# A change to a kernel

A Trainium2 kernel in raw Bass. Each change is traced through the code before it is run; then its result is given, and at the end why.

## The inputs

From the reference program:

~~~python
D_MODEL = 1024
BATCH = 1
SEQ = 128
DEPTH = 2
DEC_BATCH = 1
DEC_SEQ = 512
PAST_LEN = 128
GRID_W = 64
NORM_EPS = 1e-6
M_HEADS = 4
M_DH = 128
M_W = M_HEADS * M_DH
M_CHUNK = 64
G_HEADS = 4
G_DH = 128
G_W = G_HEADS * G_DH
G_CHUNK = 64
CONV_K = 5
A_HEADS = 8
A_KV = 2
A_DH = 64
A_GROUP = A_HEADS // A_KV
A_QW = A_HEADS * A_DH
A_KW = A_KV * A_DH
WINDOW = 128
A_BLOCK = 128
W_LEN = A_BLOCK + 2 * WINDOW
A_SCALE = A_DH ** -0.5
ROPE_BASE = 10000.0
P_HEADS = 8
P_NKEYS = 128
P_EXPERTS = P_NKEYS * P_NKEYS
P_DQ = 256
P_TOPK = 16
P_TOKBLOCK = 128
IN_SPLITS = (M_W, M_W, M_W, 2 * M_HEADS, 2 * M_HEADS, M_W,
             3 * G_W, 2 * G_HEADS, 2 * G_HEADS, G_W,
             A_QW, A_KW, A_KW, 3 * D_MODEL)
N_IN = sum(IN_SPLITS)
kernel_name = "hybrid_mlstm_gdn_swa_peer_diffusion_step"
F32 = jnp.float32
~~~

The reference program's inputs, by name, type and shape:

~~~text
x_prompt: float32 [1, 128, 1024]
x_sample: float32 [1, 512, 1024]
state_mlstm_C: float32 [1, 2, 2, 4, 128, 128]
state_mlstm_n: float32 [1, 2, 2, 4, 128]
state_mlstm_m: float32 [1, 2, 2, 4]
state_gdn_S: float32 [1, 2, 2, 4, 128, 128]
cache_attn_k: float32 [1, 2, 128, 2, 64]
cache_attn_v: float32 [1, 2, 128, 2, 64]
c: float32 [1, 1024]
c_ctx: float32 [1024]
ada_w: float32 [2, 1024, 6144]
ada_b: float32 [2, 6144]
norm1_g: float32 [2, 1024]
norm2_g: float32 [2, 1024]
w_in: float32 [2, 1024, 7968]
m_ig_b: float32 [2, 2, 4]
m_fg_b: float32 [2, 2, 4]
m_norm_g: float32 [2, 512]
g_conv_w: float32 [2, 5, 1536]
g_A_log: float32 [2, 2, 4]
g_dt_bias: float32 [2, 2, 4]
g_norm_g: float32 [2, 128]
a_qnorm_g: float32 [2, 64]
a_knorm_g: float32 [2, 64]
a_sink: float32 [2, 8]
w_br_m: float32 [2, 512, 1024]
w_br_g: float32 [2, 512, 1024]
w_br_a: float32 [2, 512, 1024]
w_out: float32 [2, 1024, 1024]
p_wq: float32 [2, 1024, 2048]
p_keys: float32 [2, 8, 2, 128, 128]
p_u: float32 [2, 16384, 1024]
p_v: float32 [2, 16384, 1024]
~~~

## The kernel

This version passes the check below. Parts that the changes do not touch are left out, as marked.

~~~python
import itertools
import math
import numpy as np
import concourse.bass as bass
from concourse import mybir
from contextlib import ExitStack, contextmanager
P = 128
DM = 1024
KD = DM // P
DEPTH = 2
NT = 5
TOK = NT * P
NH = 4
DH = 128
EPS = 1e-6
O_MQ, O_MK, O_MV, O_MI, O_MO = 0, 512, 1024, 1536, 1552
# ... lines 17 to 69 left out
    before = np.where(col >= row, 0.0, -BIG)
    after = np.where(col <= row, 0.0, -BIG)
# ... lines 72 to 76 left out
def program(nc, A, outs, scratch):
# ... lines 78 to 87 left out
    V, S, G = nc.vector, nc.scalar, nc.gpsimd
# ... lines 89 to 93 left out
    with top:
        def sb(scope, name, shape, dt=f32):
            return scope.enter_context(nc.sbuf_tensor(name, shape, dt))
        def sem(name):
            s = stage_scope[-1].enter_context(nc.semaphore(name))
            stage_sems.append(s)
            return s
# ... lines 101 to 114 left out
        pb = [top.enter_context(nc.psum_tensor(f"pb{i}", [P, 512], f32)) for i in range(8)]
        x = sb(top, "x", [P, NT, DM])
        ident = sb(top, "identity", [P, P])[:, :]
# ... lines 118 to 124 left out
        v4 = lambda a: a.rearrange("p (h s) -> p h s", h=4)
        def dram_cols(w, l, o, n):
            return w[l, :, o:o + n].rearrange("(k p) n -> p k n", p=P)
        chain_sem, chain_at = {}, {}
        def chain(name, eng):
            if name not in chain_sem:
                chain_sem[name], chain_at[name] = sem(f"{name}_chain"), 0
            def link(ins):
                chain_at[name] += 1
                ins.then_inc(chain_sem[name], 1)
                eng.wait_ge(chain_sem[name], chain_at[name])
            return link
        with stage():
            s_con = sem("constants_in")
            s_x = sem("x_in")
            s_cd = sem("cond_in")
            s_sil = sem("cond_done")
            s_lb = sem("base_cleared")
            with nc.Block() as block:
                @block.sync
                def _(sp):
                    sp.dma_start(ident[:, :], A["consts"][:, COFF["ident"][0]:COFF["ident"][0] + P]).then_inc(s_con, 16)
# ... lines 147 to 160 left out
        hT = hS = con = ones = lev = levT = sel = yT = alpha = betar = cols = decbc = None
        def layer(l):
            nonlocal hT, hS, con, ones, lev, levT, sel, yT, alpha, betar, cols, decbc
            with stage():
                stage_modulation(l)
            with ExitStack() as mix:
# ... lines 167 to 170 left out
                hS = [sb(mix, f"hS_{n}", [P, KD, TOK], f32r) for n in ("hi", "lo")]
# ... lines 172 to 174 left out
                cols = sb(mix, "cols", [P, NT, 4, 16])
                decbc = sb(mix, "decbc", [P, NT, 16])
                for b, build in enumerate((stage_mlstm, stage_deltanet, stage_attention)):
                    yT[b] = sb(mix, f"yT{b}", [P, 4, TOK])
                    with stage():
                        build(l)
# ... lines 181 to 188 stand in the diff
            return last
        def stage_modulation(l):
            ada_in = [sem(f"ada_in{k}") for k in range(KD)]
            ada_b_in, ada_done, mod_done, mod_out, s_sq, s_ms, s_rt, s_rs = [sem("ada_" + n) for n in (
                "bias_in", "product", "mod_done", "mod_out", "squared", "mean_square", "root", "rstd")]
            NCH = 4
            with ExitStack() as st:
                W = sb(st, "adaW", [P, KD, NCH * 512])
# ... lines 197 to 200 left out
                rows = lambda n: slice(32 * n, 32 * n + 2)
                with nc.Block() as block:
                    @block.sync
                    def _(sp):
                        for k in range(KD):
# ... lines 206 to 249 left out
        def norm_first(l, h, AB, proj_sems, chunks, Wb, Ws, ahead):
            s_in, s_mul, s_h, s_tr, s_evA, s_evV, con_in = [sem("nrm_" + n) for n in ("in", "mul", "h", "tr", "evA", "evV", "con_in")]
            w_in, w_hi, w_lo = proj_sems[0], proj_sems[1], proj_sems[2]
            with nc.Block() as block:
                @block.sync
                def _(sp):
# ... lines 256 to 259 left out
                    sp.dma_start(Wb[0][:, :, :], dram_cols(w, l, o, CW)).then_inc(w_in[0], 16)
# ... lines 261 to 263 left out
                    sp.dma_start(Wb[1][:, :, :], dram_cols(w, l, o, CW)).then_inc(w_in[1], 16)
                    sp.wait_ge(con_in, 16)
                @block.gpsimd
                def _(pool):
                    ahead["gpsimd"](pool)
                    pool.wait_ge(w_hi, 1)
                    G.tensor_tensor(Ws[0][1][:, :, :], Wb[0][:, :, :], Ws[0][0][:, :, :], ALU.subtract).then_inc(w_lo, 1)
                @block.scalar
                def _(act):
                    act.wait_ge(w_in[0], 16)
                    S.activation(Ws[0][0][:, :, :], Wb[0][:, :, :], ACT.Copy).then_inc(w_hi, 1)
                    for t in range(NT):
                        for j in range(2):
                            act.wait_ge(s_tr, 2 * t + j + 1)
                            S.activation(hS[0][:, 4 * j:4 * j + 4, t * P:(t + 1) * P], v4(pb[2 * (t % 2) + j][:, :]), ACT.Copy).then_inc(s_evA, 1)
                @block.vector
                def _(dve):
                    dve.wait_ge(s_in, 64)
                    for t in range(NT + 1):
# ... lines 283 to 288 left out
                        if t >= 1:
                            for j in range(2):
                                dve.wait_ge(s_evA, 2 * t - 1 + j)
                                part = (slice(None), slice(4 * j, 4 * j + 4), slice((t - 1) * P, t * P))
                                V.tensor_tensor(hS[1][part], v4(pb[2 * ((t - 1) % 2) + j][:, :]), hS[0][part], ALU.subtract).then_inc(s_evV, 1)
# ... lines 294 to 303 left out
        def gate_rows(l, scope, rowbuf):
            (r_w, r_wz, r_wc, r_clr, r_small, r_p1, r_p2, r_absz, r_exp, r_one, r_ln, r_ea, r_sg, r_mm, r_em, r_ai0, r_ai,
             r_wk0, r_wk, r_dsel, r_dec, r_tr, r_col, r_mout) = [sem("row_" + n) for n in (
# ... lines 307 to 310 left out
            w16s = [sb(scope, f"w16{n}", [P, 2, KD, 16], f32r) for n in ("hi", "lo")]
            w1, w2 = [[sb(scope, f"w{j}{n}", [P, KD, P], f32r) for n in ("hi", "lo")] for j in (1, 2)]
# ... lines 313 to 319 left out
            def sync(sp):
                for j, o in enumerate((O_MI, O_GA)):
                    sp.dma_start(w16[:, j, :, :], dram_cols(A["w_in"], l, o, 16)).then_inc(r_w, 16)
# ... lines 323 to 339 left out
            def gpsimd(pool):
                link = chain("pool", pool)
                G.memset(small[:, :], 0.0).then_inc(r_clr, 1)
                for w in (w1, w2):
                    for half in w:
                        G.memset(half[:, :, :].bitcast(f32), 0.0).then_inc(r_wz, 1)
# ... lines 346 to 349 left out
                for q in range(4):
                    d, isg = q // 2, q % 2
                    for j in range(2):
                        lo = w16s[j][:, isg, :, 4 * d:4 * d + 4]
                        hi = w16s[j][:, isg, :, 8 + 4 * d:12 + 4 * d]
                        soft, other = (lo, hi) if isg else (hi, lo)
                        G.tensor_copy(w1[j][:, :, 32 * q:32 * q + 4], soft).then_inc(r_wc, 1)
                        G.tensor_copy(w2[j][:, :, 32 * q:32 * q + 4], other).then_inc(r_wc, 1)
            def tensor_at(pe, i):
                if i == 0:
                    pe.wait_ge(r_wc, 16)
                    for j, (w, done) in enumerate(((w1, r_p1), (w2, r_p2))):
                        for k2, (o, n) in enumerate(HALVES):
                            product(pb[4 + 2 * j + k2][:, 0:n], lambda a, k: w[a][:, k, :], lambda a, k: hS[a][:, k, o:o + n], KD).then_inc(done, 1)
# ... lines 364 to 450 left out
                    V.tensor_copy(cols[:, t, :, :].rearrange("p j (q h) -> p j q h", q=4), src).then_inc(r_col, 1)
            return dict(sync=sync, gpsimd=gpsimd), dict(sync_after=sync_after, tensor_at=tensor_at, scalar=scalar, vector=vector)
        CW = 256
        def weight_buffers(scope, name, n_raw=3):
            return ([sb(scope, f"{name}_W{i}", [P, KD, CW]) for i in range(n_raw)],
# ... lines 456 to 465 stand in the diff
            def run(l, Wb, Ws):
                n_raw = len(Wb)
                with nc.Block() as block:
                    @block.sync
                    def _(sp):
                        if "sync" in beside:
                            beside["sync"](sp)
# ... lines 473 to 490 stand in the diff
                        if "tensor" in beside:
                            beside["tensor"](pe)
# ... lines 493 to 517 stand in the diff
                            if on_act[i]:
                                act.wait_ge(done, i + 1)
                                for out, a, b in pieces:
                                    src = pb[i % nb][:, a:b] if len(out.shape) == 2 else pb[i % nb][:, a:b].rearrange("p (h s) -> p h s", s=P)
                                    last = S.activation(out, src, ACT.Copy, scale=func) if isinstance(func, float) else S.activation(out, src, func)
                                last.then_inc(evA, 1)
                            if "scalar" in beside:
# ... lines 525 to 530 stand in the diff
                            if not on_act[i]:
                                dve.wait_ge(done, i + 1)
                                for out, a, b in pieces:
                                    src = pb[i % nb][:, a:b] if len(out.shape) == 2 else pb[i % nb][:, a:b].rearrange("p (h s) -> p h s", s=P)
                                    last = V.tensor_scalar(out, src, func, None, ALU.mult)
                                last.then_inc(evV, 1)
            return run
        FT, BT = (0, 1, 2, 3, 4), (0, 4, 3, 2, 1)
        def stage_mlstm(l):
            ada_in = [sem(f"ada_in{b}") for b in range(4)]
            ada_b_in, ada_done, ada_sum, ada_gain, ada_out = [sem("ada_" + n) for n in ("bias_in", "product", "bias_added", "gained", "out")]
            (m_st_in, m_zero, m_kt, m_ktev, m_D, m_KQ, m_dm, m_E, m_S, m_inter, m_is, m_intra, m_num, m_kw, m_upd, m_C, m_out, m_O) = [
                sem("m_" + n) for n in ("state_in", "zeroed", "k_transposed", "k_tokens", "D", "KQ", "masked", "E", "S", "inter",
                                        "inter_scaled", "intra", "num", "k_weighted", "update", "C", "state_out", "O")]
            with ExitStack() as st:
# ... lines 546 to 548 left out
                v1 = sb(st, "m_v1", [P, NT, 4, DH + 1])
                rowbuf = sb(st, "m_rows", [P, 7, TOK])
                mo = rowbuf[:, 0:4, :].rearrange("p j s -> p (j s)").rearrange("p (t e) -> p t e", t=NT)
                chunks = [(A["w_in"], o + CW * j) for o in (O_MQ, O_MK, O_MV, O_MO) for j in range(2)]
# ... lines 553 to 559 left out
                with ExitStack() as wst:
                    ahead, beside = gate_rows(l, wst, rowbuf)
                    Wb, Ws = weight_buffers(wst, "m", 2)
                    proj_sems = project_sems("mproj")
                    AB = rowbuf[:, :, :].rearrange("p j s -> p (j s)")[:, 0:4 * DM].rearrange("p (j g d) -> p j g d", j=2, g=2)
                    norm_first(l, h, AB, proj_sems, chunks, Wb, Ws, ahead)
                    project("mproj", chunks, jobs, beside, 4, proj_sems)(l, Wb, Ws)
                kt = sb(st, "m_k", [P, NT, 4, DH])
                O = sb(st, "m_O", [P, NT, 512])
                with ExitStack() as sc:
                    C = [[sb(sc, f"m_C{g}{d}", [P, 4, DH + 1]) for d in range(2)] for g in range(2)]
# ... lines 571 to 587 left out
                    with nc.Block() as block:
                        @block.sync
                        def _(sp):
# ... lines 591 to 597 left out
                            for d in range(2):
                                sp.dma_start(C[1][d][:, :, 0:DH], A["state_mlstm_C"][0, l, d, :, :, :].rearrange("h d e -> d h e")).then_inc(m_st_in, 16)
                                sp.dma_start(C[1][d][:, :, DH], A["state_mlstm_n"][0, l, d, :, :].rearrange("h d -> d h"),
                                             allow_slow_non_contiguous=True).then_inc(m_st_in, 16)
                            sp.wait_ge(m_C, 2)
                            for d in range(2):
                                sp.dma_start(new_C[0, l, d, :, :, :].rearrange("h d e -> d h e"), C[0][d][:, :, 0:DH]).then_inc(m_out, 16)
                                sp.dma_start(new_n[0, l, d, :, :].rearrange("h d -> d h"), C[0][d][:, :, DH],
                                             allow_slow_non_contiguous=True).then_inc(m_out, 16)
                            for g in range(1, 4):
                                load_modulation(g)
                            sp.wait_ge(ada_sum, 16)
                            sp.wait_ge(ada_gain, 4)
                            for j in range(4):
                                sp.dma_start(modd[:, 2 * DM:].rearrange("r (g j n) -> j r g n", g=4, j=4)[j], mod[quarter(j), :, :]).then_inc(ada_out, 16)
                            sp.wait_ge(m_out, 64)
# ... lines 614 to 627 stand in the diff
                                if u >= 2:
                                    pool.wait_ge(m_upd, u - 1)
                                G.tensor_tensor(kw[d][:, :, :], kt[:, c, :, :],
                                                cols[:, c, 1, 8 * d:8 * d + 4, None].to_broadcast([P, 4, DH]), ALU.mult).then_inc(m_kw, 1)
                        @block.tensor
                        def _(pe):
                            def modulation(g):
                                if g:
                                    pe.wait_ge(ada_sum, 4 * g)
                                for k in range(KD):
                                    if k % 2 == 0:
                                        pe.wait_ge(ada_in[k // 2], 16 * (g + 1))
                                    for j in range(4):
                                        last = mm(bM[quarter(j), 0:CW], condT[:, k, :], Wm[k // 2][:, k % 2, CW * j:CW * j + CW], start=(k == 0), stop=(k == KD - 1))
                                last.then_inc(ada_done, 1)
                            for t in range(NT):
                                if t >= 2:
                                    pe.wait_ge(m_ktev, t - 1)
                                for h in range(4):
                                    last = tr(pb[6 + t % 2][:, h * P:(h + 1) * P], kT[:, h, sl(t)], ident)
                                last.then_inc(m_kt, 1)
                            pe.wait_ge(m_zero, 1)
# ... lines 650 to 698 left out
                        def _(act):
                            for t in range(NT):
                                act.wait_ge(m_kt, t + 1)
                                S.activation(kt[:, t, :, :], v4(pb[6 + t % 2][:, :]), ACT.Copy).then_inc(m_ktev, 1)
# ... lines 703 to 716 left out
                        def _(dve):
                            link = chain("dve", dve)
                            for p in range(NT):
                                for d in range(2):
# ... lines 721 to 723 left out
                                    V.tensor_tensor(v4(E[d][:, :]), v4(bD[d][:, :]), mask[:, None, :].to_broadcast([P, 4, P]), ALU.min).then_inc(m_dm, 1)
# ... lines 725 to 745 left out
                                if p:
# ... lines 747 to 750 left out
                                    for j in range(4):
                                        V.tensor_tensor(mod[quarter(j), g, :], bM[quarter(j), 0:CW], mod[quarter(j), g, :], ALU.add).then_inc(ada_sum, 1)
# ... lines 753 to 767 left out
        def finish_mixer(which, l, O, gate, gain, width):
            s_in, s_gg, s_sq, s_ms, s_rt, s_y, s_tr, s_ev = [sem(f"fin_{n}") for n in (
# ... lines 770 to 825 left out
        def stage_attention(l):
# ... lines 827 to 831 left out
            with ExitStack() as st:
# ... lines 833 to 930 left out
                with ExitStack() as sc_:
# ... lines 932 to 935 left out
                    lo = (0, 1, 1, 2, 3)
                    hi = (0, 2, 3, 4, 4)
# ... lines 938 to 940 left out
                    with nc.Block() as block:
# ... lines 942 to 993 left out
                        def _(dve):
                            link = chain("dve", dve)
                            def mask(t):
# ... lines 997 to 1010 left out
                                V.tensor_tensor(mx[:, b, 1, :], sink[:, :], mx[:, b, 0, :], ALU.subtract).then_inc(a_df, 1)
                                dve.wait_ge(a_df, t + 1)
                                V.tensor_scalar(mx[:, b, 0, :], mx[:, b, 0, :], -1.0, None, ALU.mult).then_inc(a_nm, 1)
                            def o_evac(t):
                                dve.wait_ge(a_ot, t + 1)
                                V.tensor_copy(yT[2][:, :, t * P:(t + 1) * P], v4(pb[7][:, :])).then_inc(a_oe, 1)
# ... lines 1017 to 1031 left out
                        def _(act):
                            for t in range(NT):
# ... lines 1034 to 1040 left out
                                for h in range(AH):
                                    i = 8 * t + h
                                    act.wait_ge(a_pt, i + 1)
                                    if i >= 2:
                                        act.wait_ge(a_pv, i - 1)
                                    S.activation(pT[:, h % 2, 0:nk[t]], pb[4 + h % 2][:, 0:nk[t]], ACT.Copy).then_inc(a_pe, 1)
        NLEV = 7
        CH = 12
        TPAD = TOK + 6
# ... lines 1050 to 1058 stand in the diff
                "At_level", "X", "X_copied", "Y", "kvw", "W", "W_copied", "vn", "vn_copied", "inter", "inter_scaled", "intra", "O", "update",
                "S", "state_out")]
            with ExitStack() as st:
                O = sb(st, "g_O", [P, NT, 512])
                tokens = st.enter_context(ExitStack())
                qkv = sb(tokens, "g_qkv", [P, CH, TPAD])
# ... lines 1065 to 1070 left out
                with ExitStack() as cst:
# ... lines 1072 to 1076 left out
                    def clear_pads(pool):
                        for o, n in ((0, 2), (P + 2, 2), (TPAD - 2, 2)):
                            last = G.memset(qkv[:, :, o:o + n], 0.0)
# ... lines 1080 to 1116 left out
                with ExitStack() as cst:
# ... lines 1118 to 1122 left out
                    with nc.Block() as block:
                        @block.gpsimd
                        def _(pool):
# ... lines 1126 to 1129 left out
                            G.memset(coef[0:4, 0:1], float(DH)).then_inc(g_eps, 1)
                            G.memset(coef[0:4, 1:2], DH * EPS).then_inc(g_eps, 1)
                            G.memset(pick[:, 7:8], 1.0).then_inc(g_eps, 1)
                        @block.scalar
                        def _(act):
# ... lines 1135 to 1142 left out
                            for i in range(NT):
                                act.wait_ge(g_ktr, i + 1)
                                S.activation(vt[:, i, :], pb[6 + i % 2][:, :], ACT.Copy).then_inc(g_vte, 1)
                        @block.vector
                        def _(dve):
                            V.tensor_copy(spread[:, :, :], ident[0:8, 0:8, None].to_broadcast([8, 8, P])).then_inc(g_sp, 1)
# ... lines 1149 to 1158 left out
                        def _(pe):
# ... lines 1160 to 1164 left out
                            for i in range(2 * NT):
                                t, o = i % NT, (8, 4)[i // NT]
                                if i == NT:
                                    pe.wait_ge(g_sp, 1)
# ... lines 1169 to 1187 left out
                both = (0, 1)
                with ExitStack() as sc:
                    buf = lambda n: [sb(sc, f"g_{n}{d}", [P, 512]) for d in both]
                    EX, AM, AtW, Tv, Tt, QE, kb, vb, kd, it = [buf(n) for n in ("EX", "AM", "AtW", "Tv", "Tt", "QE", "kb", "vb", "kd", "it")]
                    St = [[sb(sc, f"g_S{g}{d}", [P, 512]) for d in both] for g in both]
                    bai = sb(sc, "g_bai", [P, NT, 16])
                    bk = [[pb[4 * d + i] for i in range(4)] for d in both]
                    bc = lambda a: a[:, None, :].to_broadcast([P, 4, P])
                    lvl = lambda d, j: bc((levT if d else lev)[:, j, :])
                    lvlT = lambda d, j: bc((lev if d else levT)[:, j, :])
                    with nc.Block() as block:
                        @block.sync
                        def _(sp):
                            for d in both:
                                sp.dma_start(v4(St[1][d][:, :]), A["state_gdn_S"][0, l, d, :, :, :].rearrange("h d e -> d h e")).then_inc(g_st_in, 16)
                            sp.wait_ge(g_S, 2)
                            for d in both:
                                sp.dma_start(new_S[0, l, d, :, :, :].rearrange("h d e -> d h e"), v4(St[0][d][:, :])).then_inc(g_out, 16)
                            sp.wait_ge(g_out, 32)
                        @block.gpsimd
                        def _(pool):
                            for d in both:
                                G.memset(St[0][d][:, :], 0.0)
                            G.memset(O[:, :, :], 0.0).then_inc(g_zero, 1)
                            G.tensor_tensor(bai[:, :, :], cols[:, :, 0, :], cols[:, :, 3, :], ALU.mult).then_inc(g_bai, 1)
                            pool.wait_ge(g_bai, 1)
                            for p in range(NT):
                                for d in both:
# ... lines 1216 to 1218 left out
                                    k3, v3 = v4(kt[:, c, :]), v4(vt[:, c, :])
                                    w = lambda a: a[:, :, None].to_broadcast([P, 4, DH])
                                    G.tensor_tensor(v4(kb[d][:, :]), k3, bai[:, c, r:r + 4, None].to_broadcast([P, 4, DH]), ALU.mult)
                                    G.tensor_tensor(v4(vb[d][:, :]), v3, cols[:, c, 3, r:r + 4, None].to_broadcast([P, 4, DH]), ALU.mult)
                                    G.tensor_tensor(v4(kd[d][:, :]), k3, cols[:, c, 1, r:r + 4, None].to_broadcast([P, 4, DH]), ALU.mult).then_inc(g_kb, 1)
                                for j in range(1, NLEV):
# ... lines 1225 to 1231 stand in the diff
                                        G.tensor_tensor(v4(AM[d][:, :]), v4(AtW[d][:, :]), lvlT(d, j), ALU.mult).then_inc(g_atm, 1)
                        @block.tensor
                        def _(pe):
                            pe.wait_ge(g_zero, 1)
                            for p in range(NT):
                                for d in both:
                                    u, c = 2 * p + d, tile(d, p)
                                    r = slice(64 * d + 32, 64 * d + 64)
# ... lines 1240 to 1253 left out
                                for d in both:
# ... lines 1255 to 1258 left out
                                    for h in range(4):
                                        last = tr(B[3][:, sl(h)], Tv[d][:, sl(h)], ident)
                                    last.then_inc(g_ket, 1)
                                for d in both:
                                    u, B = 2 * p + d, bk[d]
                                    pe.wait_ge(g_A, u + 1)
                                    for h in range(4):
                                        last = tr(B[0][:, sl(h)], AM[d][:, sl(h)], ident)
                                    last.then_inc(g_at, 1)
                                for j in range(1, NLEV):
                                    for d in both:
# ... lines 1270 to 1276 stand in the diff
                                    for d in both:
# ... lines 1278 to 1283 stand in the diff
                                            last = mm(B[3][:, sl(h)], EX[d][:, sl(h)], Tt[d][:, sl(h)], start=True, stop=True)
                                        last.then_inc(g_Y, 1)
                                for d in both:
                                    u, B = 2 * p + d, bk[d]
                                    pe.wait_ge(g_T, 14 * p + 2 * (NLEV - 1) + d + 1)
                                    pe.wait_ge(g_kb, u + 1)
# ... lines 1290 to 1294 left out
                                for d in both:
# ... lines 1296 to 1315 left out
                        def _(act):
                            for p in range(NT):
# ... lines 1318 to 1320 left out
                                for d in both:
                                    act.wait_ge(g_at, 2 * p + d + 1)
                                    S.activation(AtW[d][:, :], bk[d][0][:, :], ACT.Copy).then_inc(g_atc, 1)
                                for j in range(1, NLEV):
                                    for d in both:
                                        act.wait_ge(g_X, 12 * p + 2 * (j - 1) + d + 1)
                                        S.activation(EX[d][:, :], bk[d][1][:, :], ACT.Copy).then_inc(g_Xc, 1)
                                for d in both:
                                    u, c, B = 2 * p + d, tile(d, p), bk[d]
                                    act.wait_ge(g_W, u + 1)
                                    S.activation(AtW[d][:, :], B[1][:, :], ACT.Copy, scale=-1.0).then_inc(g_Wc, 1)
# ... lines 1332 to 1340 left out
                        def _(dve):
                            link = chain("dve", dve)
                            for p in range(NT):
                                for d in both:
                                    dve.wait_ge(g_D, 2 * p + d + 1)
                                    V.tensor_tensor(v4(EX[d][:, :]), v4(bk[d][0][:, :]), bc(K("maskB" if d else "maskF")), ALU.min).then_inc(g_dm, 1)
                                for d in both:
# ... lines 1348 to 1351 left out
                                    V.tensor_tensor(Tv[d][:, :], EX[d][:, :], B[1][:, :], ALU.mult).then_inc(g_QE, 1)
                                for d in both:
                                    u, c, B = 2 * p + d, tile(d, p), bk[d]
                                    dve.wait_ge(g_ket, u + 1)
                                    for h in range(4):
                                        last = V.scalar_tensor_tensor(out=AM[d][:, sl(h)], in0=B[3][:, sl(h)], scalar=cols[:, c, 3, 8 * d + 4 + h:8 * d + 5 + h],
                                                                      in1=K("strictF" if d else "strictB"), op0=ALU.mult, op1=ALU.mult)
                                    last.then_inc(g_A, 1)
# ... lines 1360 to 1367 stand in the diff
                                for j in range(1, NLEV):
                                    for d in both:
                                        B = bk[d]
                                        dve.wait_ge(g_Y, 12 * p + 2 * (j - 1) + d + 1)
                                        if j < NLEV - 1:
                                            V.tensor_tensor(Tv[d][:, :], Tv[d][:, :], B[2][:, :], ALU.subtract)
                                        V.tensor_tensor(Tt[d][:, :], Tt[d][:, :], B[3][:, :], ALU.subtract).then_inc(g_T, 1)
                                for d in both:
                                    u, B = 2 * p + d, bk[d]
                                    dve.wait_ge(g_vn, u + 1)
                                    V.tensor_copy(Tv[d][:, :], B[2][:, :]).then_inc(g_vnc, 1)
                                for d in both:
# ... lines 1380 to 1385 left out
                                    V.tensor_tensor(O[:, c, :], O[:, c, :], it[d][:, :], ALU.add).then_inc(g_O, 1)
# ... lines 1387 to 1400 left out
        def stage_merge(l):
            e_w, e_wb = [[sem(f"e_{n}{i}") for i in range(2)] for n in ("gate_w_in", "branch_w_in")]
            (e_hi, e_lo, e_gt, e_g, e_b, e_sg, e_pr, e_ad, e_tr, e_mhi, e_mlo, e_o, e_om, e_x) = [sem("e_" + n) for n in (
# ... lines 1404 to 1406 left out
            with ExitStack() as st:
                mg = sb(st, "mg", [P, NT, DM])
                Wg = [sb(st, f"e_Wg{i}", [P, KD, CW]) for i in range(2)]
                Ws = [[sb(st, f"e_W{part}{i}", [P, KD, CW], f32r) for part in ("hi", "lo")] for i in range(2)]
# ... lines 1411 to 1416 left out
                with nc.Block() as block:
                    @block.sync
                    def _(sp):
                        for n in range(NG3 + QB):
                            if n >= 2:
                                sp.wait_ge(e_lo, n - 1)
                            if n < NG3:
                                sp.dma_start(Wg[n % 2][:, :, :], dram_cols(A["w_in"], l, O_GATE + CW * n, CW)).then_inc(e_w[n % 2], 16)
# ... lines 1425 to 1427 left out
                            else:
                                sp.dma_start(Wg[n % 2][:, :, :], dram_cols(A["w_out"], l, CW * (n - NG3), CW)).then_inc(e_w[n % 2], 16)
# ... lines 1430 to 1435 left out
                    def _(pe):
                        for n in range(NG3):
                            pe.wait_ge(e_lo, n + 1)
                            pe.wait_ge(e_wb[n % 2], 16 * (n // 2 + 1))
                            for t in range(NT):
# ... lines 1441 to 1444 left out
                                product(pb[2 * (i % 2)][:, 0:CW], lambda a, k: hS[a][:, k, ts], lambda a, k: Ws[n % 2][a][:, k, :], KD).then_inc(e_g, 1)
# ... lines 1446 to 1459 left out
                        for q in range(QB):
                            n = NG3 + q
                            pe.wait_ge(e_lo, n + 1)
                            for t in range(NT):
# ... lines 1464 to 1468 left out
                                product(pb[i % 2][:, 0:CW], lambda a, k: hS[a][:, k, t * P:(t + 1) * P], lambda a, k: Ws[n % 2][a][:, k, :], KD).then_inc(e_o, 1)
                    @block.scalar
                    def _(act):
                        def weights_hi(n):
                            act.wait_ge(e_w[n % 2], 16 * (n // 2 + 1))
                            if n >= 2:
                                act.wait_ge(*products_of(n - 2))
                            S.activation(Ws[n % 2][0][:, :, :], Wg[n % 2][:, :, :], ACT.Copy).then_inc(e_hi, 1)
                        weights_hi(0)
                        for n in range(NG3):
                            weights_hi(n + 1)
                            for t in range(NT):
# ... lines 1481 to 1484 left out
                                S.activation(sg[:, i % 4, :], pb[2 * (i % 2)][:, 0:CW], ACT.Sigmoid).then_inc(e_sg, 1)
                        for t in range(NT):
                            for j in range(2):
                                act.wait_ge(e_tr, 2 * t + j + 1)
                                S.activation(hS[0][:, 4 * j:4 * j + 4, t * P:(t + 1) * P], v4(pb[4 + 2 * (t % 2) + j][:, :]), ACT.Copy).then_inc(e_mhi, 1)
# ... lines 1490 to 1492 left out
                    def _(dve):
                        def weights_lo(n):
                            dve.wait_ge(e_hi, n + 1)
                            V.tensor_tensor(Ws[n % 2][1][:, :, :], Wg[n % 2][:, :, :], Ws[n % 2][0][:, :, :], ALU.subtract).then_inc(e_lo, 1)
                        weights_lo(0)
                        for n in range(NG3):
                            weights_lo(n + 1)
                            for t in range(NT):
# ... lines 1501 to 1503 left out
                                V.tensor_tensor(sg[:, i % 4, :], sg[:, i % 4, :], pb[2 * (i % 2) + 1][:, 0:CW], ALU.mult).then_inc(e_pr, 1)
                        for t in range(NT):
                            for j in range(2):
                                dve.wait_ge(e_mhi, 2 * t + j + 1)
                                sl_ = (slice(None), slice(4 * j, 4 * j + 4), slice(t * P, (t + 1) * P))
                                V.tensor_tensor(hS[1][sl_], v4(pb[4 + 2 * (t % 2) + j][:, :]), hS[0][sl_], ALU.subtract).then_inc(e_mlo, 1)
                        dve.wait_ge(e_gt, 32)
                        for q in range(QB):
                            if q < QB - 1:
                                weights_lo(NG3 + q + 1)
                            for t in range(NT):
# ... lines 1515 to 1520 left out
                                V.tensor_tensor(sg[:, i % 4, :], pb[i % 2][:, 0:CW], gt[:, min(t, 1), cw(q)], ALU.mult).then_inc(e_om, 1)
# ... lines 1522 to 1894 left out
~~~

## The check

Each version is built for the chip and then run in the instruction-level simulator with its race detector on. The run must end, and the outputs must be finite and agree with the reference within bounds. A version can fail by a data race, a semaphore race, a deadlock, NaN or inf, wrong values, a read of memory that it has not written, or a refusal by the build. The simulator fills memory that was never written with NaN and refuses most reads of bytes that still belong to an earlier tile. The race detector takes semaphore waits and drains, with what follows from them, as order. Queue order serves between TensorE's matmuls and transposes, except in the row-tile case below; on another engine it does not order a compute instruction's write after an earlier compute instruction's read, whatever the distance. It also counts as data races, when nothing orders them, two engines on one PSUM bank and 32-partition quadrant, reads included; two matmuls from different row tiles of one tiling mode into one bank and quadrant; and two Pool instructions in which different Q7 cores both read or both write the same 16 partitions, the cores being counted from each operand's start partition. A wait on an engine's compute instruction covers its earlier compute instructions. Most reads of SBUF or PSUM bytes last written under another tensor's name are refused, padding included.

## Change 1, to the kernel above

~~~diff
--- before.py
+++ after.py
@@ -181,8 +181,10 @@
                 with stage():
                     stage_merge(l)
             stage_peer(l)
-        def product(out, lhs, rhs, n_k):
+        def product(out, lhs, rhs, n_k, ready=None):
             for k in range(n_k):
+                if ready:
+                    ready(k)
                 mm(out, lhs(0, k), rhs(0, k), start=(k == 0), stop=False)
                 mm(out, lhs(0, k), rhs(1, k), start=False, stop=False)
                 last = mm(out, lhs(1, k), rhs(0, k), start=False, stop=(k == n_k - 1))
@@ -456,10 +458,12 @@
                     [[sb(scope, f"{name}_W{part}{i}", [P, KD, CW], f32r) for part in ("hi", "lo")] for i in range(2)])
         HALVES = ((0, 320), (320, 320))
         def project_sems(name):
-            return [sem(f"{name}_w_in{i}") for i in range(3)], *[sem(f"{name}_{n}") for n in ("w_hi", "w_lo", "product", "evac_act", "evac_dve")]
+            return [sem(f"{name}_w_in{i}") for i in range(3)], *[sem(f"{name}_{n}") for n in (
+                "w_hi", "w_lo", "product", "evac_act", "evac_dve", "first_hi", "first_lo")], [sem(f"{name}_first_in{j}") for j in range(2)]
         def project(name, chunks, jobs, beside=None, nb=8, begun=None):
             beside = beside or {}
-            in_, hi, lo, done, evA, evV = begun or project_sems(name)
+            in_, hi, lo, done, evA, evV, first_hi, first_lo, first_in = begun or project_sems(name)
+            base = 0 if begun else 1
             on_act = ["vector" in beside or j[5] in (ACT.Sigmoid, ACT.Silu) or i % 2 == 0 for i, j in enumerate(jobs)]
             act_before = [sum(on_act[:i]) for i in range(len(jobs) + 1)]
             last_job = {j[0]: i for i, j in enumerate(jobs)}
@@ -473,18 +477,25 @@
                         for n, (w, o) in enumerate(chunks):
                             if begun and n < 2:
                                 continue
-                            if n >= n_raw:
-                                sp.wait_ge(lo, n - n_raw + 1)
-                            sp.dma_start(Wb[n % n_raw][:, :, :], dram_cols(w, l, o, CW)).then_inc(in_[n % n_raw], 16)
+                            if n == n_raw and base:
+                                sp.wait_ge(first_lo, 2)
+                            elif n >= n_raw:
+                                sp.wait_ge(lo, n - n_raw + 1 - base)
+                            if n == 0:
+                                for j in range(2):
+                                    ks = slice(4 * j, 4 * j + 4)
+                                    sp.dma_start(Wb[0][:, ks, :], w[l, 512 * j:512 * j + 512, o:o + CW].rearrange("(k p) n -> p k n", p=P)).then_inc(first_in[j], 16)
+                            else:
+                                sp.dma_start(Wb[n % n_raw][:, :, :], dram_cols(w, l, o, CW)).then_inc(in_[n % n_raw], 16)
                         if "sync_after" in beside:
                             beside["sync_after"](sp)
                     @block.gpsimd
                     def _(pool):
                         if "gpsimd" in beside:
                             beside["gpsimd"](pool)
-                        for n in range(1 if begun else 0, len(chunks)):
+                        for n in range(1, len(chunks)):
                             W, (Wh, Wl) = Wb[n % n_raw], Ws[n % 2]
-                            pool.wait_ge(hi, n + 1)
+                            pool.wait_ge(hi, n + 1 - base)
                             G.tensor_tensor(Wl[:, :, :], W[:, :, :], Wh[:, :, :], ALU.subtract).then_inc(lo, 1)
                     @block.tensor
                     def _(pe):
@@ -493,25 +504,30 @@
                         for i, (n, kind, c, tokens, pieces, func) in enumerate(jobs):
                             if "tensor_at" in beside:
                                 beside["tensor_at"](pe, i)
-                            pe.wait_ge(lo, n + 1)
+                            if n or begun:
+                                pe.wait_ge(lo, n + 1 - base)
                             if i >= nb:
                                 pe.wait_ge(evA if on_act[i - nb] else evV,
                                            act_before[i - nb + 1] if on_act[i - nb] else i - nb + 1 - act_before[i - nb + 1])
+                            ready = (lambda k: pe.wait_ge(first_lo, k // 4 + 1) if k % 4 == 0 else None) if i == 0 and base else None
                             if kind == "rows":
-                                last = product(pb[i % nb][:, 0:CW], lambda a, k: hS[a][:, k, c * P:(c + 1) * P], lambda a, k: Ws[n % 2][a][:, k, :], KD)
+                                last = product(pb[i % nb][:, 0:CW], lambda a, k: hS[a][:, k, c * P:(c + 1) * P], lambda a, k: Ws[n % 2][a][:, k, :], KD, ready)
                             else:
                                 o, w = tokens
-                                last = product(pb[i % nb][:, 0:w], lambda a, k: Ws[n % 2][a][:, k, c * P:(c + 1) * P], lambda a, k: hS[a][:, k, o:o + w], KD)
+                                last = product(pb[i % nb][:, 0:w], lambda a, k: Ws[n % 2][a][:, k, c * P:(c + 1) * P], lambda a, k: hS[a][:, k, o:o + w], KD, ready)
                             last.then_inc(done, 1)
                     @block.scalar
                     def _(act):
                         def weights_hi(n):
-                            act.wait_ge(in_[n % n_raw], 16 * (n // n_raw + 1))
+                            act.wait_ge(in_[n % n_raw], 16 * (n // n_raw + 1 - (base if n % n_raw == 0 else 0)))
                             if n >= 2:
                                 act.wait_ge(done, last_job[n - 2] + 1)
                             S.activation(Ws[n % 2][0][:, :, :], Wb[n % n_raw][:, :, :], ACT.Copy).then_inc(hi, 1)
                         if not begun:
-                            weights_hi(0)
+                            for j in range(2):
+                                act.wait_ge(first_in[j], 16)
+                                ks = slice(4 * j, 4 * j + 4)
+                                S.activation(Ws[0][0][:, ks, :], Wb[0][:, ks, :], ACT.Copy).then_inc(first_hi, 1)
                         for i, (n, kind, c, tokens, pieces, func) in enumerate(jobs):
                             if n + 1 < len(chunks) and (i == 0 or jobs[i - 1][0] != n):
                                 weights_hi(n + 1)
@@ -525,6 +541,11 @@
                                 beside["scalar"](act, i)
                     @block.vector
                     def _(dve):
+                        if not begun:
+                            for j in range(2):
+                                dve.wait_ge(first_hi, j + 1)
+                                ks = slice(4 * j, 4 * j + 4)
+                                V.tensor_tensor(Ws[0][1][:, ks, :], Wb[0][:, ks, :], Ws[0][0][:, ks, :], ALU.subtract).then_inc(first_lo, 1)
                         if "vector" in beside:
                             beside["vector"](dve, evA)
                         for i, (n, kind, c, tokens, pieces, func) in enumerate(jobs):
@@ -614,14 +635,14 @@
                             sp.wait_ge(ada_out, 64)
                         @block.gpsimd
                         def _(pool):
+                            for d in range(2):
+                                G.memset(C[0][d][:, :, :], 0.0)
+                            G.memset(v1[:, :, :, DH:DH + 1], 1.0)
+                            G.memset(O[:, :, :], 0.0).then_inc(m_zero, 1)
                             for j in range(4):
                                 pool.dma_start(mod[quarter(j), :, :], A["ada_b"][l, None, 2 * DM:].rearrange("o (g j n) -> j o g n", g=4, j=4)[j].to_broadcast(
                                     [2, 4, CW])).then_inc(ada_b_in, 16)
                                 pool.dma_start(gain2[quarter(j), :], A["norm2_g"][l, None, CW * j:CW * j + CW].to_broadcast([2, CW])).then_inc(ada_b_in, 16)
-                            for d in range(2):
-                                G.memset(C[0][d][:, :, :], 0.0)
-                            G.memset(v1[:, :, :, DH:DH + 1], 1.0)
-                            G.memset(O[:, :, :], 0.0).then_inc(m_zero, 1)
                             for u, (p, d) in enumerate(units):
                                 c = tile(d, p)
                                 pool.wait_ge(m_ktev, NT)
@@ -1050,9 +1071,9 @@
         TCONV = TOK + 2
         def stage_deltanet(l):
             (g_cw, g_cwt, g_cwe, g_pad, g_eps, g_cv, g_si, g_sq, g_ss, g_sr, g_ri, g_rb, g_nr, g_ktr, g_kte, g_vte,
-             g_bai, g_sp) = [sem("g_" + n) for n in (
+             g_bai, g_sp, g_Ar, g_Tv0) = [sem("g_" + n) for n in (
                 "conv_w_in", "conv_w_transposed", "conv_w_evac", "pads_zeroed", "eps_set", "conv", "silu", "squared", "square_sum", "root",
-                "inverse_norm", "inverse_norm_spread", "normed", "kv_transposed", "k_evac", "v_evac", "beta_decay", "spread_set")]
+                "inverse_norm", "inverse_norm_spread", "normed", "kv_transposed", "k_evac", "v_evac", "beta_decay", "spread_set", "A_read", "Tv_begun")]
             (g_st_in, g_zero, g_D, g_KK, g_dm, g_E, g_QE, g_ket, g_A, g_at, g_atc, g_T, g_atm, g_X, g_Xc, g_Y, g_kb, g_W, g_Wc, g_vn, g_vnc,
              g_in, g_inc, g_it, g_O, g_up, g_S, g_out) = [sem("g_" + n) for n in (
                 "state_in", "zeroed", "D", "KK_QK", "masked", "E", "E_products", "KE_transposed", "A", "A_transposed", "At_copied", "T",
@@ -1225,7 +1246,7 @@
                                     for d in both:
                                         u = 2 * p + d
                                         if j == 1:
-                                            pool.wait_ge(g_T, 14 * p + d + 1)
+                                            pool.wait_ge(g_Ar, u + 1)
                                             pool.wait_ge(g_atc, u + 1)
                                         else:
                                             pool.wait_ge(g_X, 12 * p + 2 * (j - 2) + d + 1)
@@ -1270,7 +1291,10 @@
                                         B = bk[d]
                                         n = 12 * p + 2 * (j - 1) + d
                                         pe.wait_ge(g_atm, n + 1)
-                                        pe.wait_ge(g_T, 14 * p + 2 * (j - 1) + d + 1)
+                                        if j == 1:
+                                            pe.wait_ge(g_Tv0, 2 * p + d + 1)
+                                        else:
+                                            pe.wait_ge(g_T, 14 * p + 2 * (j - 1) + d + 1)
                                         for h in range(4):
                                             last = mm(B[1][:, sl(h)], AM[d][:, sl(h)], Tv[d][:, sl(h)], start=True, stop=True)
                                         last.then_inc(g_X, 1)
@@ -1278,6 +1302,8 @@
                                         B = bk[d]
                                         n = 12 * p + 2 * (j - 1) + d
                                         pe.wait_ge(g_Xc, n + 1)
+                                        if j == 1:
+                                            pe.wait_ge(g_T, 14 * p + d + 1)
                                         for h in range(4):
                                             if j < NLEV - 1:
                                                 mm(B[2][:, sl(h)], Tt[d][:, sl(h)], EX[d][:, sl(h)], start=True, stop=True)
@@ -1360,8 +1386,13 @@
                                 for d in both:
                                     u = 2 * p + d
                                     dve.wait_ge(g_A, u + 1)
-                                    link(V.tensor_tensor(v4(Tv[d][:, :]), v4(AM[d][:, :]), lvl(d, 0), ALU.mult))
-                                    link(V.tensor_tensor(v4(Tv[d][:, :]), bc(ident), v4(Tv[d][:, :]), ALU.subtract))
+                                    V.tensor_tensor(v4(Tv[d][:, :]), v4(AM[d][:, :]), lvl(d, 0), ALU.mult).then_inc(g_Ar, 1)
+                                for d in both:
+                                    u = 2 * p + d
+                                    dve.wait_ge(g_Ar, u + 1)
+                                    V.tensor_tensor(v4(Tv[d][:, :]), bc(ident), v4(Tv[d][:, :]), ALU.subtract).then_inc(g_Tv0, 1)
+                                for d in both:
+                                    u = 2 * p + d
                                     dve.wait_ge(g_atc, u + 1)
                                     link(V.tensor_tensor(v4(Tt[d][:, :]), v4(AtW[d][:, :]), lvlT(d, 0), ALU.mult))
                                     V.tensor_tensor(v4(Tt[d][:, :]), bc(ident), v4(Tt[d][:, :]), ALU.subtract).then_inc(g_T, 1)
~~~

### Trace

Step 1. Hunks in order.
- `product` gains `ready=None`, called before each k's matmuls.
- `project_sems` returns nine items: `in_`, seven semaphores and the two-element `first_in`. `project` sets `base`.
- Sync loads chunk 0 of a non-begun projection as two halves of `Wb[0]`. Waits on `lo` shift by `base`.
- Pool drops chunk 0. PE waits on `first_lo` inside job 0.
- ACT splits chunk 0's hi part, and DVE computes its lo part.
- `stage_mlstm`: the Pool memsets of `C[0]`, `v1` and `O` move ahead of the eight Pool DMAs.
- `stage_deltanet`: new `g_Ar` and `g_Tv0`. Pool's j=1 wait, PE's X and Y waits at j=1, and the DVE start of Tv and Tt change.

Step 2. Do the tuples unpack? The starred list holds w_hi, w_lo, product, evac_act, evac_dve, first_hi, first_lo, so the result is 1+7+1 = 9 items against `in_, hi, lo, done, evA, evV, first_hi, first_lo, first_in`, also 9. `norm_first` reads indices 0, 1 and 2, which are unchanged. In deltanet the first group has 18+2 names and 18+2 strings. Both unpackings hold.

Step 3. Begun case (mlstm, n_raw 2, base 0). Sync skips n=0 and 1. At n=2 `n == n_raw and base` is false, so it waits `lo` 1, as before. ACT waits `16 * (n // n_raw + 1)`, Pool waits `hi` n+1, PE waits `lo` n+1, and `ready` is None. The DVE addition is under `if not begun`. Every count equals the old one.

Step 4. Non-begun case, base 1, n_raw 2 in `gproj`. Chunk 0: `first_in[0]` and `first_in[1]` each receive one DMA of 16, so neither wait can be met by the other's partial completions. The source `w[l, 512*j:512*j+512, o:o+CW]` becomes [128,4,256], and the destination `Wb[0][:, ks, :]` is [128,4,256]. Global k = 4j+k' gives the row 128k+p, the same as `dram_cols`.

ACT writes `Ws[0][0]` half j after `first_in[j]`. DVE subtracts after `first_hi` j+1. Is that legal? Both inputs and the output are SBUF, and the f32r output form is the same as in `weights_lo` of the merge stage. All start at partition 0, so the different-quadrant hang in the Trainium skill's VectorE page cannot arise.

PE at job 0: k=0 waits `first_lo` 1 and k=4 waits `first_lo` 2. The lambda is parenthesised before its outer `if i == 0 and base`, so it is None elsewhere. Matmuls k=0..3 touch only half 0. Later jobs of chunk 0 have no wait of their own, but they follow job 0's waits on the same PE queue. Does job 0 belong to chunk 0? ACT calls only `weights_hi(n + 1)` at i=0, and `weights_hi(0)` had to precede job 0, so the job order starts at n=0.

Step 5. Shifted counts. `weights_hi(1)` takes `hi` to 1, and Pool n=1 waits `hi` 1. Its subtraction takes `lo` to 1, and PE n=1 waits `lo` 1. At n=2, sync waits `first_lo` 2, which covers both readers of `Wb[0]` (ACT through `first_hi`, then DVE). `in_[0]` then gets its first 16, and ACT waits 16*(1+1-1)=16. At n=3 sync waits `lo` 1, the end of chunk 1, and ACT waits `in_[1]` 32. At n=4 sync waits `lo` 2 and ACT waits `in_[0]` 32. All match.

Step 6. Reuse of `Ws[0]` at n=2 now has DVE as its earlier writer and reader. ACT waits `done` of `last_job[0]`; PE reached that only after `first_lo` 2, so the DVE read of `Ws[0][0]` is covered. Pool writes `Ws[0][1]` after `hi` 2, which follows the same point, so the write after DVE's write is ordered. Could there be a cycle? DVE's first work needs ACT, ACT needs sync, and sync issues chunk 0 without a wait of its own. The `beside["sync"]` and `beside["vector"]` bodies for non-begun projections are left out. No printed line makes one wait on the other.

Step 7. mlstm memsets. They write `C[0]`, `v1`'s last column and `O`; the DMAs write `mod` and `gain2`. The byte sets are disjoint, neither group had a wait on the other, and `m_zero` still sits on the last memset. `ada_b_in` still totals 128. Pool's next instruction still waits `m_ktev`. Nothing needed the old order.

Step 8. Deltanet DVE at p=0. After `g_A` 1, `Tv[0] = AM[0]*lvl` takes `g_Ar` to 1; after `g_A` 2, `Tv[1]` takes it to 2. Is `Tv[1]` still being read? PE transposes it into B[3], and DVE waited `g_ket` for both d in the AM loop above. The second loop waits `g_Ar` 1, then 2, before reading Tv in place, so the read after write has a semaphore. `g_Tv0` becomes 1, then 2. The third loop waits `g_atc`, keeps `link` between the two Tt operations, and raises `g_T` to 1, then 2. At p=4 the values are `g_Ar` 9 and 10, and `g_T` 57 and 58 = 14*4+1, +2.

Step 9. Pool j=1 overwrites `AM[d]` after `g_Ar` u+1 and `g_atc` u+1. Readers of AM are the DVE product (`g_Ar`) and the PE transpose (`g_at`, then ACT's `g_atc`). Both are closed. The removed `g_T` wait had also covered DVE's read of `AtW`, but Pool only reads AtW. ACT rewrites AtW only after `g_W`, which PE issues after `g_T` 14p+12+d+1, so DVE's read is finished. Pool's reads are covered by `g_atm`, on which PE waits.

Step 10. PE X at j=1 reads AM (`g_atm`) and Tv (`g_Tv0` 2p+d+1), and writes B[1]. DVE's last read of B[1] was the `g_QE` product, earlier than `g_Tv0` on DVE, whose completed increment covers earlier ones. DVE's concurrent Tt work uses SBUF only, so there is no bank conflict. ACT then writes `EX[d]` after `g_X`. Might a DVE read of EX still be open? The EX reads precede `g_A`, hence `g_Tv0`. It is closed.

Step 11. PE Y at j=1 reads Tt and waits `g_T` 14p+d+1, placed before both the B[2] and B[3] matmuls. B[3]'s DVE reader ended by `g_A`. DVE's j=1 update waits `g_Y`, which follows PE's reads of both Tv and Tt and the waits on both initial values. A middle trip, p=2, j=3, d=1: PE waits `g_T` 28+4+2=34; the increments before it are 28+2+4=34. At j=6 the wait is 14p+10+d+1, unchanged.

Step 12. Same-engine write after read across p: next p's DVE write of AM follows the product that read AM, and DVE itself waited that product's `g_Ar`. Next p's Tt write waits `g_atc`, behind PE transposes issued after the previous W and Y products. Is there a new cycle? `g_Ar` needs only `g_A`; Pool needs that plus `g_atc`; X needs Pool and `g_Tv0`; `g_T` needs `g_atc`, not X. The chain runs one way.

Step 13. No fault appears in the printed lines. The riskiest access is Pool's early overwrite of `AM[d]` at j=1, which `pool.wait_ge(g_Ar, u + 1)` together with the `g_atc` wait closes. Next is the unlocked Tt read, closed by `pe.wait_ge(g_T, 14 * p + d + 1)`. The remaining doubt lies in the left-out `beside` bodies. The forecast is that the version passes.

Verdict before the run: it passes the check (chance of passing: 90 in 100).

### Result

The version passed the check. It also gave the right result on a Trainium2 chip.

## Why change 1 passed

A near version failed with a semaphore race:

~~~text
SemaphoreRace: Activation (I-3792) waits for semaphore $103 gproj_first_in >= 16, which can be met by SP (I-3109) (incremented it to 16) and also by SP (I-3114) (incremented it to 32): on hardware the wait may pass after either.
~~~

From that version to this one:

~~~diff
--- before.py
+++ after.py
@@ -460,8 +460,8 @@
         def project_sems(name):
             return [sem(f"{name}_w_in{i}") for i in range(3)], *[sem(f"{name}_{n}") for n in (
-                "w_hi", "w_lo", "product", "evac_act", "evac_dve", "first_in", "first_hi", "first_lo")]
+                "w_hi", "w_lo", "product", "evac_act", "evac_dve", "first_hi", "first_lo")], [sem(f"{name}_first_in{j}") for j in range(2)]
         def project(name, chunks, jobs, beside=None, nb=8, begun=None):
             beside = beside or {}
-            in_, hi, lo, done, evA, evV, first_in, first_hi, first_lo = begun or project_sems(name)
+            in_, hi, lo, done, evA, evV, first_hi, first_lo, first_in = begun or project_sems(name)
             base = 0 if begun else 1
             on_act = ["vector" in beside or j[5] in (ACT.Sigmoid, ACT.Silu) or i % 2 == 0 for i, j in enumerate(jobs)]
@@ -485,5 +485,5 @@
                                 for j in range(2):
                                     ks = slice(4 * j, 4 * j + 4)
-                                    sp.dma_start(Wb[0][:, ks, :], w[l, 512 * j:512 * j + 512, o:o + CW].rearrange("(k p) n -> p k n", p=P)).then_inc(first_in, 16)
+                                    sp.dma_start(Wb[0][:, ks, :], w[l, 512 * j:512 * j + 512, o:o + CW].rearrange("(k p) n -> p k n", p=P)).then_inc(first_in[j], 16)
                             else:
                                 sp.dma_start(Wb[n % n_raw][:, :, :], dram_cols(w, l, o, CW)).then_inc(in_[n % n_raw], 16)
@@ -526,5 +526,5 @@
                         if not begun:
                             for j in range(2):
-                                act.wait_ge(first_in, 32 if j else 16)
+                                act.wait_ge(first_in[j], 16)
                                 ks = slice(4 * j, 4 * j + 4)
                                 S.activation(Ws[0][0][:, ks, :], Wb[0][:, ks, :], ACT.Copy).then_inc(first_hi, 1)
~~~

The easiest place to break is chunk 0 of a projection that is not `begun`. Its load is now two DMAs into `Wb[0]`, both issued by SP with no wait between them, while ACT wants to start on half 0 alone. This version gives each half its own semaphore: `.then_inc(first_in[j], 16)` and `act.wait_ge(first_in[j], 16)`. Each reaches 16 only through its own DMA.

The near version put both DMAs on one `first_in` and waited `32 if j else 16`. Its message names Activation (I-3792) waiting for `gproj_first_in >= 16`, which SP (I-3109) or SP (I-3114) could meet. These are likely the loads of j=0 and j=1, with the j=0 wait. The wait for 32 needs both DMAs and is not named.

The rule is in the message and in the Trainium skill's DMA page: a DMA's increment of 16 is a sum over engines that finish independently, so two in-flight DMAs on one semaphore can fill each other's count. The copy into `Ws[0][0]` could then read a part of half 0 that had not landed. That harm on a chip was not run.

Downstream, `first_hi` and `first_lo` are raised by one engine each. PE waits `first_lo` at `k // 4 + 1`, and SP's reload at `n == n_raw` waits for 2.

The trace in hindsight. The forecast was right. Step 4 decided it: neither `first_in` wait can be met "by the other's partial completions", which is exactly the near version's fault. Step 5 recounts correctly: at n=2 ACT waits `in_[0]` 16, at n=4 SP waits `lo` 2 and ACT `in_[0]` 32. Step 6 holds too, since `done` of `last_job[0]` lies behind `first_lo` 2. Step 13 ranked another access as the riskiest and did not name this one. Steps 6 and 13 left the `beside` bodies of projections that are not begun open, as left out. The simulator pass settles that no deadlock or race arose there in the check, and the separate chip run gave the right result.

To carry over. When one load is split into two DMAs, with nothing ordering the second after the first or after the wait, so that a consumer can start on the first part, check that each part that is awaited alone has its own semaphore, since a threshold of 16 on a shared one can be filled by either DMA.
